# A change to a kernel

A Trainium2 kernel in raw Bass. Each change is traced through the code before it is run; then its result is given, and at the end why.

## The inputs

From the reference program:

~~~python
D_MODEL = 1024
BATCH = 1
SEQ = 512
DEPTH = 1
DEC_BATCH = 8
DEC_SEQ = 1
PAST_LEN = 4096
PAGE_SIZE = 128
D_CONV = D_MODEL
D_POOL = D_MODEL // 2
N_POOL_GROUPS = 4
POOL_GROUP = D_POOL // N_POOL_GROUPS
POOL_OUT_GROUP = D_MODEL // N_POOL_GROUPS
POOL_WINDOWS = (2, 4, 8, 16)
POOL_STATE = max(POOL_WINDOWS) - 1
CONV_WIDTH = 3
D_FF = ((8 * D_MODEL // 3 + 127) // 128) * 128
ALPHA = (2.0 * DEPTH) ** 0.25
BETA = (8.0 * DEPTH) ** -0.25
LN_EPS = 1e-5
SPLITS = [D_CONV, 2 * D_CONV, 3 * D_CONV, 3 * D_CONV + D_POOL, 3 * D_CONV + D_POOL + D_MODEL]
D_IN = 3 * D_CONV + D_POOL + 2 * D_MODEL
kernel_name = "gated_conv_pool_macaron_deepnorm_step"
_drawn_inputs = setup_inputs
def setup_inputs(seed: int = 0) -> dict:
    key = jax.random.key(seed)
    ks = jax.random.split(key, 24)
    f32 = jnp.float32
    nrm = lambda k, shape, s: jax.random.normal(k, shape, f32) * s
    L = DEPTH
    return {
        "x_prompt": nrm(ks[0], (BATCH, SEQ, D_MODEL), 1.0),
        "x_sample": nrm(ks[1], (DEC_BATCH, DEC_SEQ, D_MODEL), 1.0),
        "state_conv": nrm(ks[2], (L, DEC_BATCH, CONV_WIDTH - 1, D_CONV), 1.0),
        "state_pool": nrm(ks[3], (L, DEC_BATCH, POOL_STATE, D_POOL), 1.0),
        "ln1_g": 1.0 + nrm(ks[4], (L, D_MODEL), 0.02),
        "ln1_b": nrm(ks[5], (L, D_MODEL), 0.02),
        "ffn1_wg": nrm(ks[6], (L, D_MODEL, D_FF), D_MODEL ** -0.5),
        "ffn1_wu": nrm(ks[7], (L, D_MODEL, D_FF), D_MODEL ** -0.5),
        "ffn1_wd": nrm(ks[8], (L, D_FF, D_MODEL), BETA * D_FF ** -0.5),
        "w_in": nrm(ks[9], (L, D_MODEL, D_IN), D_MODEL ** -0.5),
        "conv_w": nrm(ks[10], (L, CONV_WIDTH, D_CONV), CONV_WIDTH ** -0.5),
        "pool_w": nrm(ks[11], (L, N_POOL_GROUPS, POOL_GROUP, POOL_OUT_GROUP), POOL_GROUP ** -0.5),
        "pool_scale": 1.0 + nrm(ks[12], (L, D_MODEL), 0.02),
        "w_out": nrm(ks[13], (L, D_MODEL, D_MODEL), BETA * D_MODEL ** -0.5),
        "ln2_g": 1.0 + nrm(ks[14], (L, D_MODEL), 0.02),
        "ln2_b": nrm(ks[15], (L, D_MODEL), 0.02),
        "ffn2_wg": nrm(ks[16], (L, D_MODEL, D_FF), D_MODEL ** -0.5),
        "ffn2_wu": nrm(ks[17], (L, D_MODEL, D_FF), D_MODEL ** -0.5),
        "ffn2_wd": nrm(ks[18], (L, D_FF, D_MODEL), BETA * D_FF ** -0.5),
        "ln3_g": 1.0 + nrm(ks[19], (L, D_MODEL), 0.02),
        "ln3_b": nrm(ks[20], (L, D_MODEL), 0.02),
    }
def setup_inputs(seed=0):
    import zlib
    import numpy as np
    out = dict(_drawn_inputs(seed))
    spreads = {}
    factors = {'pool_scale': 8.0, 'ln2_g': 2.842, 'ln2_b': 2.844, 'ln3_g': 2.834, 'ln3_b': 2.948}
    for name, (base, spread) in spreads.items():
        noise = np.random.default_rng([zlib.crc32(name.encode()), seed]).standard_normal(out[name].shape)
        drawn = base * np.exp(spread * noise) if base else spread * noise
        out[name] = __import__('jax').numpy.asarray(drawn.astype(out[name].dtype))
    for name, factor in factors.items():
        out[name] = (out[name] * factor).astype(out[name].dtype)
    return out
~~~

## The kernel

This version passes the check below. Parts that the changes do not touch are left out, as marked.

~~~python
from contextlib import ExitStack
import concourse.bass as bass
from concourse import mybir
ALU = mybir.AluOpType
ACT = mybir.ActivationFunctionType
AX_X = mybir.AxisListType.X
F32 = mybir.dt.float32
F32R = mybir.dt.float32r
P = 128
LN_EPS = 1e-5
POOL_WINDOWS = (2, 4, 8, 16)
BLOCKS = 8
# ... lines 13 to 20 left out
def build(nc, x_prompt, x_sample, state_conv, state_pool, ln1_g, ln1_b, ffn1_wg, ffn1_wu, ffn1_wd,
# ... lines 22 to 31 left out
    H = N // 2
    HB = T - H
    K = D // P
# ... lines 35 to 43 left out
    UNITS = [None]
# ... lines 45 to 50 left out
    MIX = [None, ("BP", 0), ("GG", 0), ("CH", 1), ("GB", 1), ("PP", 1), ("CH", 2), ("GB", 2), ("GG", 1), ("CH", 3),
# ... lines 52 to 54 left out
    WINDOWS_IN, Q_IN, POOL_LOAD = {2: 1, 6: 2, 13: 3}, {3: 1, 8: 2, 14: 3}, {2: 0, 4: 1, 7: 2, 14: 3}
    MU = len(MIX) - 1
    MIX_BEHIND = {3: (0, 1), 4: (2,), 7: (3,)}
    MIXING = 2
# ... lines 59 to 61 left out
    NEXT = {0: MIXING, 1: 1}
# ... lines 63 to 66 left out
    CLOSING = [4, 4, 4]
    EARLY = [K - c for c in CLOSING]
# ... lines 69 to 79 left out
    with ExitStack() as ctx:
# ... lines 81 to 113 left out
        up_sum = temps[:, 0:2 * H]
# ... lines 115 to 181 left out
        def bank(pair, h):
            return ps[:, 2 * pair + h, 0:H]
# ... lines 184 to 233 left out
        q_taken = sem("q_taken")
        u_taken = sem("u_taken")
        out_done = sem("out_done")
        class Ffn:
            def __init__(self, n):
# ... lines 239 to 241 left out
                self.hid_made = sem(f"hid_made{n}")
# ... lines 243 to 249 left out
        class Norm:
            def __init__(self, n):
# ... lines 252 to 255 left out
                self.centred = sem(f"centred{n}")
# ... lines 257 to 260 left out
                self.chain = sem(f"chain{n}")
# ... lines 262 to 270 left out
        norm = [Norm(1), Norm(2), Norm(3)]
# ... lines 272 to 296 left out
        tails_copied = sem("tails_copied")
# ... lines 298 to 301 left out
        M_MADE = {}
# ... lines 303 to 312 left out
        number = {}
# ... lines 314 to 359 left out
        RING, FIRST, MIXED, SECOND, LAST = ((wh, wl, raw), (first_hi, first_lo, first_raw), (mixed_hi, mixed_lo, mixed_raw),
# ... lines 361 to 386 left out
        def open_place(what, j, where, free_after):
            area[what], slot[what] = where, 2 * j
            free[what] = free_after
            landing(what, SLOTS + (4 if where is LAST else 5 if where is LATE else j))
            split_next(what)
        def unit_no(n, p):
            return UNITS_BEFORE[n] + p
        def up_no(n, p):
            ups = sum(u[0] == "up" for u in UNITS[1:])
            before = {0: 0, MIXING: ups, 1: ups + MU}[n]
            return before + (p if n == MIXING else sum(u[0] == "up" for u in UNITS[1:p + 1]))
# ... lines 398 to 410 left out
        for n in range(2):
            for p in range(2, NU + 1):
                unit_place(n, p)
            for d in range(K):
# ... lines 415 to 418 left out
                for j in MIX_BEHIND.get(d, ()) if n == 0 else ():
                    open_place(("mix", j), j, MIXED, number[0, "P7", NU])
            if n == 0:
                for p in range(1, MU + 1):
                    unit_place(MIXING, p)
                for d in range(K):
                    if d != APART:
                        chunk_place(("out", d), CHUNK_AT[d], 2)
                    else:
                        open_place(("out", d), 0, LAST, number[MIXING, "P7", MU])
# ... lines 429 to 436 stand in the diff
        def block_of(what, k):
# ... lines 438 to 452 left out
        MID_NO = {}
# ... lines 454 to 484 left out
        def _(sp):
# ... lines 486 to 497 left out
            def load_pool_weights(g):
                if g:
                    sp.wait_ge(w_used, number["pool", g - 1, 1])
                else:
                    sp.wait_ge(norm[0].ready, K)
# ... lines 503 to 584 left out
        def _(pool):
# ... lines 586 to 594 left out
            def split(what):
                pool.wait_ge(hi_ready, hi_no[what])
                lo, raw_, hi = held(LO, what), held(RAW, what), held(HI, what).bitcast(F32)
                if in_halves(what):
                    nc.gpsimd.tensor_tensor(lo[:, 0:HK, :], raw_[:, 0:HK, :], hi[:, 0:HK, :],
                                            ALU.subtract).then_inc(lo_ready, 1)
                    nc.gpsimd.tensor_tensor(lo[:, HK:, :], raw_[:, HK:, :], hi[:, HK:, :],
                                            ALU.subtract).then_inc(lo_ready, 1)
                    return
                nc.gpsimd.tensor_tensor(lo, raw_, hi, ALU.subtract).then_inc(lo_ready, 1)
            def split_unit(n, p):
                pool.wait_ge(hi_ready, hi_no[n, p])
                if p == 3 and n != MIXING:
                    pool.wait_ge(t13_made, unit_no(n, p))
                else:
                    pool.wait_ge(t4_made, unit_no(n, p))
                for name in ("B11", "B21", "B22"):
                    if name == "B21":
                        pool.wait_ge(t4_made, unit_no(n, p))
                    s = slot[n, name, p]
                    nc.gpsimd.tensor_tensor(slots(wl_slot, s, n, p), slots(raw_slot, s, n, p),
                                            slots(wh_slot, s, n, p).bitcast(F32), ALU.subtract).then_inc(lo_ready, 1)
            def split_ffn(n, p_first):
                for p in range(p_first, NU + 1):
                    split_unit(n, p)
# ... lines 620 to 625 stand in the diff
                    pool.wait_ge(norm[n].round, 4 * h + kk + 1)
                    nc.gpsimd.tensor_tensor(pair_tiles(xl, kk, h), pair_tiles(x32, kk, h),
                                            pair_tiles(xh, kk, h).bitcast(F32), ALU.subtract).then_inc(norm[n].ready, 1)
# ... lines 629 to 637 stand in the diff
                    pool.wait_ge(w_used, number["pool", g - 1, 1])
                src = pext[:, g % 2, :]
# ... lines 640 to 645 left out
            def q_rest(g):
                pool.wait_ge(q_round, g + 1)
                at = (g + 1) % 2
                nc.gpsimd.tensor_tensor(win_lo[:, at, 0:N], win[:, at, 0:N], qh[:].bitcast(F32),
                                        ALU.subtract).then_inc(q_ready, 1)
# ... lines 651 to 653 left out
            def m_rest(t):
                pool.wait_ge(m_round, t + 1)
                nc.gpsimd.tensor_tensor(ml[:, t, :], ymix[:], mh[:, t, :].bitcast(F32), ALU.subtract).then_inc(m_ready, 1)
# ... lines 657 to 662 left out
            q_rest(0)
            for p in range(1, MU + 1):
                if p < MU:
# ... lines 666 to 691 stand in the diff
            for kk in range(POOL_FROM, K // 2):
                nc.gpsimd.tensor_tensor(pair_tiles(x32, kk, 1), pair_tiles(x32, kk, 1), offset_twice,
                                        ALU.subtract).then_inc(pool_minus, 1)
        @block.scalar
        def _(act):
# ... lines 697 to 701 left out
            def round_unit(n, p):
                for name in ("B11", "B22", "B21"):
                    act.wait_ge(land[slot[n, name, p]], landed[n, name, p])
                s = slice(slot[n, "B11", p], slot[n, "B11", p] + 3)
                copy(slots(wh_slot, s, n, p), slots(raw_slot, s, n, p)).then_inc(hi_ready, 1)
            def round_thirteen(n, p):
                act.wait_ge(t2_made if p > 2 else t13_made, unit_no(n, p))
                if p > 2 and free[n, "T1", p]:
                    act.wait_ge(w_used, max(free[n, "T1", p], free[n, "T3", p]))
                copy(thirteen(wh_slot, n, p), thirteen_whole(n, p)).then_inc(t13_round, 1)
            def round_twenty_four(n, p):
                act.wait_ge(t4_made, unit_no(n, p))
                copy(twenty_four(wh_slot, n, p), twenty_four(raw_slot, n, p)).then_inc(t24_round, 1)
# ... lines 715 to 738 left out
            def square_tile(n, m, t=None, h=None):
                s = norm[n]
                act.wait_ge(s.centred, m + 1)
                if m == 0:
                    nc.scalar.activation(square_sum, x32[:, 0, :], ACT.Square).then_inc(s.squared, 1)
                    return
                if m >= 2:
                    act.wait_ge(s.q_sum, m - 1)
                if h is None:
                    nc.scalar.activation(square, x32[:, m, :], ACT.Square).then_inc(s.squared, 1)
                else:
                    nc.scalar.activation(half(square, h), half(x32[:, t, :], h), ACT.Square).then_inc(s.squared, 1)
# ... lines 751 to 756 left out
            def ffn_steps(n):
                s = ffn[n]
                def gate_opened(f):
                    act.wait_ge(w_used, number[n, "open", 2 * f])
                    nc.scalar.activation(two(gate[f]), pair_of(2 * f), ACT.Silu).then_inc(s.gate_on, 1)
                def hid_up(f, pair):
                    act.wait_ge(s.hid_made, f + 1)
                    if f == 0:
                        act.wait_ge(w_used, number[n, "open", 3])
# ... lines 766 to 777 left out
                def round_mid(f):
                    if f not in MID_NO:
                        return
                    act.wait_ge(s.mid_made, MID_NO[f])
                    i = (f - GROUP_AT[group_of(f)]) // 2
                    if f % 2:
                        ins = copy(mid_hi[:, :, i, :], mid32[:, :, i, :])
                    if f % 2 == 0 or i == 0:
                        ins = copy(half(xh[:, i, :], 1), fourth_whole(i))
                    ins.then_inc(s.mid_round, 1)
                def second_gate(p):
                    act.wait_ge(w_used, number[n, "Q4", p])
                    x_bank = bank((p + 1) % 2, 1)
                    nc.scalar.activation(x_bank, x_bank, ACT.Silu).then_inc(s.on2, 1)
                def unit_steps(p):
                    was = UNITS[p - 1] or ("open", 1)
                    no = up_no(n, p)
                    x_bank, z_bank = bank((p + 1) % 2, 1), bank(2, (p + 1) % 2)
                    down = UNITS[p][0] == "down"
                    def keep(out, in_, product, taken):
                        if down:
                            return
                        act.wait_ge(w_used, number[n, product, p])
# ... lines 801 to 810 left out
                    keep(first_q, z_bank, "Q5", q_taken)
                    if was[0] == "up":
                        second_gate(p - 1)
                    if 1 < p < NU:
                        round_thirteen(n, p + 1)
                    elif p == NU:
                        round_chunk((n, "down", 1))
                    if was[0] == "up":
                        hid_up(was[1], p % 2)
# ... lines 820 to 829 stand in the diff
                        nc.scalar.activation(bank((p + 1) % 2, 0), gate_sum, ACT.Silu).then_inc(s.on1, 1)
                round_form(n, 0)
                if n == 0:
                    parameters()
                    round_thirteen(n, 1)
# ... lines 835 to 850 left out
                round_chunk((n, "down", 4))
                if n == 0:
                    round_chunk(("mix", 2))
                round_chunk((n, "down", 5))
                square_tile(2 * n, 0)
# ... lines 856 to 863 stand in the diff
                act.wait_ge(y_turned, t + 1)
                for side in range(2):
                    copy(yrow[:, t, side * 512:(side + 1) * 512], ps[:, ROW_BANK[t][side], :]).then_inc(y_copied[0], 1)
            def norm_steps(n, last=False):
                s = norm[n]
                first = EARLY[n]
# ... lines 870 to 874 left out
                for h in range(1 if last else 2):
                    act.wait_ge(s.chain, (4, 8 + 6)[h])
# ... lines 877 to 881 left out
                    for kk in range(K // 2):
# ... lines 883 to 891 left out
                        if not last:
                            act.wait_ge(s.biased, 4 * h + kk + 1)
# ... lines 894 to 899 stand in the diff
                row_copies_of(0)
                act.wait_ge(s.chain, 8 + 6)
# ... lines 902 to 910 left out
                    nc.scalar.activation(v, v, ACT.Identity, bias=b, scale=g).then_inc(s.biased, 1)
# ... lines 912 to 920 stand in the diff
                    act.wait_ge(q_made, g - 1)
# ... lines 922 to 937 left out
            def first_tap(t):
                act.wait_ge(u_made, t + 1)
                if t:
                    act.wait_ge(m_ready, t)
                else:
                    act.wait_ge(pads_made, 3)
                copy(utail[:, t, 0:CS], uext[:, T:T + 2])
                copy(utail[:, t, CS:CS + NS], usmp[:, :, CS])
                act.wait_ge(states_copied, t + 1)
                w0 = par[:, 7 * K + t:7 * K + t + 1]
                nc.scalar.activation(ymix[:, T:N], usmp[:, :, 0], ACT.Copy, scale=w0)
                nc.scalar.activation(ymix[:, 0:T], uext[:, 0:T], ACT.Copy, scale=w0).then_inc(tap_made, 1)
# ... lines 950 to 952 left out
            def mixed_first(u):
                kind, t = MIX[u]
                q = (u + 1) % 2
                if kind in ("GG", "GB"):
                    act.wait_ge(w_used, number[MIXING, "Q4", u])
                    nc.scalar.activation(bank(q, 1), bank(q, 1), ACT.Sigmoid).then_inc(sig_second, 1)
                if kind == "GG":
                    act.wait_ge(u_taken, up_no(MIXING, u))
                    act.wait_ge(q_taken, up_no(MIXING, u))
                    nc.scalar.activation(up_sum, up_sum, ACT.Sigmoid).then_inc(sig_sum, 1)
                elif kind == "BP":
                    act.wait_ge(u_taken, up_no(MIXING, u))
                    act.wait_ge(q_taken, up_no(MIXING, u))
                    copy_p(1, half(up_sum, 0), half(up_sum, 1))
                elif kind == "PP":
                    act.wait_ge(w_used, number[MIXING, "Q4", u])
                    act.wait_ge(p_taken, up_no(MIXING, u))
                    copy_p(2, bank(q, 0), bank(q, 1))
                    act.wait_ge(u_taken, up_no(MIXING, u))
                    act.wait_ge(q_taken, up_no(MIXING, u))
                    copy_p(3, half(up_sum, 0), half(up_sum, 1))
                elif kind == "CH":
                    conv_states(t)
            def mix_unit(p):
                no = up_no(MIXING, p)
                x_bank, z_bank = bank((p + 1) % 2, 1), bank(2, (p + 1) % 2)
                def keep(out, in_, product, taken):
# ... lines 980 to 992 stand in the diff
                if p == 1:
                    round_q(0)
                elif p < MU:
                    round_thirteen(MIXING, p + 1)
# ... lines 997 to 1010 left out
                if p in POOLED:
                    g, j = POOLED[p]
                    act.wait_ge(w_used, number["pool", g, j])
# ... lines 1014 to 1025 left out
            act.wait_ge(w_used, number["mix", 0])
            copy_p(0, bank(0, 0), bank(0, 1))
            act.wait_ge(w_used, number["mix", 1])
# ... lines 1029 to 1035 stand in the diff
            round_chunk(("out", 3))
            round_m(K - 1)
            round_chunk(("out", 4))
            round_chunk(("out", 5))
            for t in range(EARLY[1]):
                square_tile(1, t)
                if t < 3:
                    round_chunk((1, "open", t))
                else:
# ... lines 1045 to 1050 stand in the diff
                        copied.on(copy(utrow[:, b * 512:(b + 1) * 512], ps[0:CS + NS, 6 + b, :]))
                    copied.on(copy(ptrow[:], ps[0:PS + NS, 4, :]))
                    act.wait_ge(tails_copied, 3)
                    act.dma_start(conv_prompt[0, 0], utrow[0:CS, :]).then_inc(tails_out, 16)
# ... lines 1055 to 1063 stand in the diff
            ffn_steps(1)
            norm_steps(2, last=True)
# ... lines 1066 to 1070 left out
        def _(dve):
# ... lines 1072 to 1106 left out
            def weight_sums(n, p):
# ... lines 1108 to 1124 left out
            def t_two(n, p):
                b22, t2 = slot[n, "B22", p], slot[n, "T2", p]
                no, whole = unit_no(n, p), thirteen_whole(n, p)
                dve.wait_ge(t13_made, no)
                if free[n, "T2", p]:
                    dve.wait_ge(w_used, free[n, "T2", p])
                tt(slots(raw_slot, t2, n, p), whole[:, 0, :], slots(raw_slot, b22, n, p), ALU.add).then_inc(t2_made, 1)
            def last_sum(n, p):
                b21, t2, t4 = (slot[n, name, p] for name in ("B21", "T2", "T4"))
                no = unit_no(n, p)
                dve.wait_ge(t2_made, no)
                dve.wait_ge(land[b21], landed[n, "B21", p])
                if free[n, "T4", p]:
                    dve.wait_ge(w_used, free[n, "T4", p])
                tt(slots(raw_slot, t4, n, p), slots(raw_slot, t2, n, p), slots(raw_slot, b21, n, p),
                   ALU.add).then_inc(t4_made, 1)
            def rest_thirteen(n, p):
                dve.wait_ge(t2_made, unit_no(n, p))
                dve.wait_ge(t13_round, unit_no(n, p))
                tt(thirteen(wl_slot, n, p), thirteen_whole(n, p), thirteen(wh_slot, n, p).bitcast(F32),
                   ALU.subtract).then_inc(t13_ready, 1)
            def rest_twenty_four(n, p):
                dve.wait_ge(t24_round, unit_no(n, p))
                tt(twenty_four(wl_slot, n, p), twenty_four(raw_slot, n, p), twenty_four(wh_slot, n, p).bitcast(F32),
                   ALU.subtract).then_inc(t24_ready, 1)
# ... lines 1150 to 1158 left out
            def form_rest(n, i):
                dve.wait_ge(form_round, FORMS_BEFORE[n] + i + 1)
                whole, hi, lo = form_of_stage[n]
                tt(lo[:, i, :], whole[:, i, :], hi[:, i, :].bitcast(F32), ALU.subtract).then_inc(form_ready, 1)
            def up_steps(n):
                s = ffn[n]
                def hid_opened(f):
                    dve.wait_ge(s.gate_on, f + 1)
                    dve.wait_ge(w_used, number[n, "open", 2 * f + 1])
                    tt(pair_of(2 * f + 1), two(gate[f]), pair_of(2 * f + 1), ALU.mult).then_inc(s.hid_made, 1)
                def hid_rest(f, pair):
# ... lines 1170 to 1184 left out
                def fourth_sum(f, pair):
                    ins = tt(fourth_whole((f - GROUP_AT[group_of(f)]) // 2), bank(pair, 0), even32[:, 1, :], ALU.subtract)
                    ins.then_inc(s.mid_made if f in MID_NO else s.mid_step, 1)
                    if f not in MID_NO:
                        step.n += 1
                def mid_sums(f, pair):
                    i = (f - GROUP_AT[group_of(f)]) // 2
                    dve.wait_ge(s.hid_round, f + 1)
                    if f % 2 == 0:
                        fourth_sum(f, pair)
                        return
                    if i:
                        dve.wait_ge(s.mid_made, MID_NO[f - 1])
                    else:
                        dve.wait_ge(s.mid_step, step.n)
                    first = step.on(stt(mid32[:, 1, i, :], fourth_whole(i), -1.0, bank(pair, 1), ALU.mult, ALU.subtract))
                    step.on(tt(mid32[:, 0, i, :], even32[:, 1, :], bank(pair, 1), ALU.subtract))
                    assert step.n == STEP_NO[f]
                    dve.wait_ge(s.mid_step, first)
                    tt(mid32[:, 2, i, :], mid32[:, 1, i, :], bank(pair, 0), ALU.add).then_inc(s.mid_made, 1)
                def mid_rest(f):
                    i = (f - GROUP_AT[group_of(f)]) // 2
                    dve.wait_ge(s.mid_round, MID_NO[f])
# ... lines 1208 to 1212 left out
                def gate_first(p):
                    dve.wait_ge(w_used, number[n, "P2", p])
                    dve.wait_ge(kept, 3 * up_no(n, p) - 2)
                    tt(gate_sum, first_p, bank((p + 1) % 2, 0), ALU.add).then_inc(p_taken, 1)
                def up_first(p):
                    dve.wait_ge(w_used, number[n, "Q3", p])
                    dve.wait_ge(kept, 3 * up_no(n, p))
                    tt(half(up_sum, 0), bank(2, (p + 1) % 2), first_u, ALU.subtract).then_inc(u_taken, 1)
                def up_second(p):
                    dve.wait_ge(w_used, number[n, "P7", p])
                    dve.wait_ge(kept, 3 * up_no(n, p) - 1)
                    tt(half(up_sum, 1), first_q, bank((p + 1) % 2, 1), ALU.subtract).then_inc(q_taken, 1)
                def hid_pair(p):
                    f = UNITS[p][1]
                    dve.wait_ge(s.on1, f - 1)
                    dve.wait_ge(s.on2, f - 1)
                    dve.wait_ge(u_taken, up_no(n, p))
                    dve.wait_ge(q_taken, up_no(n, p))
                    both = pair_of((p + 1) % 2)
                    tt(both, two(up_sum), both, ALU.mult).then_inc(s.hid_made, 1)
# ... lines 1233 to 1236 left out
                def down_add(name, p):
# ... lines 1238 to 1243 left out
                    dve.wait_ge(w_used, number[n, name, p])
# ... lines 1245 to 1248 left out
                    else:
                        dve.wait_ge(s.part, part_no["Q4", UNITS.index(("down", g - 1, K // 2 - 1))])
# ... lines 1251 to 1255 left out
                def mid_rests(f):
                    if f - 1 in MID_NO:
                        mid_rest(f - 1)
# ... lines 1259 to 1285 stand in the diff
                    hid_rest(f, pair)
                    if group_of(f) < LAST_GROUP:
                        mid_sums(f, pair)
                    gate_first(p)
                    up_first(p)
                    if first_down(p + 1):
                        up_second(p)
                        mid_rests(f)
# ... lines 1294 to 1326 left out
                def up_after_down(p):
                    weight_sums(n, p + 1)
                    t_two(n, p + 1)
                    down_add("Q4", p - 1)
                    last_sum(n, p + 1)
                    rest_thirteen(n, p + 1)
                    gate_first(p)
                    up_first(p)
                    rest_twenty_four(n, p + 1)
# ... lines 1336 to 1341 stand in the diff
                        down_after_down(p)
                    elif UNITS[p - 1][0] == "down":
# ... lines 1344 to 1346 left out
                if n == 1:
                    weight_sums(n, 2)
                    t_two(n, 2)
                    dve.wait_ge(norm[1].biased, 8)
# ... lines 1351 to 1376 left out
            def residual_free(n):
                dve.wait_ge(x_ready, 1 + K) if n == 0 else dve.wait_ge(norm[n - 1].ready, K)
            def norm_steps(n, taken, pairs, last=False):
# ... lines 1380 to 1387 left out
                tt(y, y, pair_of(2), ALU.subtract).then_inc(s.centred, 1)
# ... lines 1389 to 1391 left out
                def add(m, c, h=None):
                    n_added = m - 1
                    part = (lambda a: a) if h is None else (lambda a: half(a, h))
                    dve.wait_ge(s.centred, m + 1)
# ... lines 1396 to 1402 left out
                first = EARLY[n]
                for t in range(1, first):
                    dve.wait_ge(w_used, taken(t))
                    dve.wait_ge(s.shifted, t)
# ... lines 1407 to 1417 stand in the diff
                        if h == 0:
# ... lines 1419 to 1423 left out
                        tt(y, y, bank(i, h), ALU.add).then_inc(s.centred, 1)
                        if not (h == 1 and i == CLOSING[n] - 1):
                            add(first + CLOSING[n] * h + i, y, h)
                def statistics(h):
                    link = Signal(s.chain)
                    link.n = 8 * h
# ... lines 1430 to 1437 stand in the diff
                    then(tt(var, mean, mean, ALU.mult))
# ... lines 1439 to 1480 left out
            norm_steps(0, lambda t: number[0, "down", t], DOWN_PAIR)
# ... lines 1482 to 1485 left out
            def pooled_q(g):
                w, src, q32 = POOL_WINDOWS[g], win[:, g % 2, :], win[:, (g + 1) % 2, 0:N]
                whole, samples = pext[:, g % 2, :], psmp_of[g % 2]
                dve.wait_ge(p_copied, g + 1)
                then(nc.vector.tensor_reduce(sampsum[:], samples[:, :, PS + 1 - w:PS + 1], AX_X, ALU.add))
                dve.wait_ge(win_made, sum(range(1, g + 2)))
                then(tt(first[:, 0:w - 1], src[:, 16:16 + w - 1], rcount[:, 0:w - 1], ALU.mult))
                link.on(stt(q32[:, w - 1:T], src[:, 16 + w - 1:WP], 1.0 / w, whole[:, 16 + w - 1:WP],
                            ALU.mult, ALU.subtract))
                then(stt(q32[:, T:N], sampsum[:], 1.0 / w, samples[:, :, PS], ALU.mult, ALU.subtract))
                tt(q32[:, 0:w - 1], first[:, 0:w - 1], whole[:, 16:16 + w - 1], ALU.subtract).then_inc(q_made, 1)
            def products_u(t, by_banks, by_rows):
                if t:
                    dve.wait_ge(tap_made, t)
                first_half, second_half = by_banks
                link.on(tt(uext[:, 2:2 + H], by_rows[:, 0:H], first_half, ALU.mult))
                then(tt(usmp[:, :, CS], by_rows[:, T:N], second_half[:, HB:H], ALU.mult))
                tt(uext[:, 2 + H:2 + T], by_rows[:, H:T], second_half[:, 0:HB], ALU.mult).then_inc(u_made, 1)
# ... lines 1504 to 1514 left out
            def kept_first(p):
                dve.wait_ge(w_used, number[MIXING, "P2", p])
                dve.wait_ge(kept, 3 * up_no(MIXING, p) - 2)
                y_bank = bank((p + 1) % 2, 0)
                tt(y_bank, first_p, y_bank, ALU.add).then_inc(p_taken, 1)
            def sum_first(p):
                dve.wait_ge(w_used, number[MIXING, "Q3", p])
                dve.wait_ge(kept, 3 * up_no(MIXING, p))
                tt(half(up_sum, 0), bank(2, (p + 1) % 2), first_u, ALU.subtract).then_inc(u_taken, 1)
            def sum_second(p):
                dve.wait_ge(w_used, number[MIXING, "P7", p])
                dve.wait_ge(kept, 3 * up_no(MIXING, p) - 1)
                tt(half(up_sum, 1), first_q, bank((p + 1) % 2, 1), ALU.subtract).then_inc(q_taken, 1)
            def scale_of(t):
                return par[:, 6 * K + t:6 * K + t + 1]
            def mixed_first(u):
                kind, t = MIX[u]
                pair = pair_of((u + 1) % 2)
                dve.wait_ge(w_used, number[MIXING, "Q4", u])
                dve.wait_ge(p_taken, up_no(MIXING, u))
                dve.wait_ge(u_taken, up_no(MIXING, u))
                dve.wait_ge(q_taken, up_no(MIXING, u))
# ... lines 1537 to 1551 left out
            def mixed_second(u):
# ... lines 1553 to 1563 left out
                elif kind == "GG":
                    dve.wait_ge(sig_sum, t + 1)
# ... lines 1566 to 1573 stand in the diff
                dve.wait_ge(conv_made, 1)
                dve.wait_ge(c_copied, 2)
# ... lines 1576 to 1584 stand in the diff
                    last_sum(MIXING, p + 1)
                mixed_first(p - 1)
                if p < MU:
                    rest_thirteen(MIXING, p + 1)
                mixed_second(p - 1)
                if p in Q_IN:
                    pooled_q(Q_IN[p])
# ... lines 1592 to 1595 left out
                if p < MU:
                    rest_twenty_four(MIXING, p + 1)
            weight_sums(MIXING, 2)
            t_two(MIXING, 2)
            dve.wait_ge(norm[0].biased, 8)
            form_sums(MIXING)
# ... lines 1602 to 1610 stand in the diff
            sum_second(MU)
            mixed_first(MU)
            mixed_second(MU)
            dve.wait_ge(m_made, K)
            residual_free(1)
            norm_steps(1, lambda t: number["out", t], (0, 3, 0, 1))
            dve.wait_ge(tails_out, 64)
            up_steps(1)
            norm_steps(2, lambda t: number[1, "down", t], DOWN_PAIR, last=True)
# ... lines 1620 to 1623 left out
        def _(pe):
# ... lines 1625 to 1662 left out
            def first_opening():
# ... lines 1664 to 1672 left out
                for j in range(2):
# ... lines 1674 to 1677 left out
                    pe.wait_ge(hi_ready, hi_no[0, "open", j])
                    one_pass(j, HI, xh, each=lambda k: pe.wait_ge(x_round[k % 2], k // 2 + 1 + k % 2))
                    pe.wait_ge(lo_ready, lo_no[0, "open", j])
# ... lines 1681 to 1687 left out
            def opening(chunks, n, sums_at):
# ... lines 1689 to 1692 left out
                def lo_products(j, h):
                    for k in range(K):
                        if j == 0 and k % 2 == 0:
                            pe.wait_ge(norm[n].ready, 4 * h + k // 2 + 1)
# ... lines 1697 to 1706 left out
                for h in range(2):
                    for k in range(K):
                        if k % 2 == 0:
                            pe.wait_ge(norm[n].round, 4 * h + k // 2 + 1)
# ... lines 1711 to 1749 left out
            def spread(n, h, column, pair, ready):
                s = norm[n]
                pe.wait_ge(s.chain, ready)
# ... lines 1753 to 1777 left out
            def ffn_steps(n):
# ... lines 1779 to 1798 left out
                def fourth(p):
                    pe.wait_ge(t24_ready, unit_no(n, p))
                    if UNITS[p][0] == "up":
                        pe.wait_ge(q_taken, up_no(n, p))
                    else:
                        pe.wait_ge(s.part, part_no["P7", p])
# ... lines 1805 to 1831 left out
                def unit(p):
                    q, no = (p + 1) % 2, unit_no(n, p)
                    y_bank, x_bank, z_bank = bank(q, 0), bank(q, 1), bank(2, q)
                    down = UNITS[p][0] == "down"
# ... lines 1836 to 1880 left out
                def down_tiles():
                    nk = GROUPS[-1]
                    pe.wait_ge(lo_ready, lo_no[n, "down", 0])
# ... lines 1884 to 1887 left out
                    pe.wait_ge(lo_ready, lo_no[n, "down", 1])
# ... lines 1889 to 1891 left out
                        done(run_both(DOWN_PAIR[d], [tile(d, nk - 1)], start=False), n, "down", d)
                    for d in range(2, EARLY[2 * n]):
                        pe.wait_ge(lo_ready, lo_no[n, "down", d])
# ... lines 1895 to 1897 left out
                        elif d == 3:
                            pe.wait_ge(norm[2 * n].turn, 1)
                        done(run_both(DOWN_PAIR[d], tiles), n, "down", d)
# ... lines 1901 to 1903 left out
                def pair_free(i):
                    if i == 2:
                        pe.wait_ge(norm[2 * n].shifted, K - 1)
                    else:
                        pe.wait_ge(norm[2 * n].centred, (2, 3, None, 4)[i])
# ... lines 1909 to 1942 left out
            def mix_units():
# ... lines 1944 to 1952 left out
                def fourth(p):
                    pe.wait_ge(t24_ready, unit_no(MIXING, p))
                    pe.wait_ge(q_taken, up_no(MIXING, p))
# ... lines 1956 to 1991 left out
                def unit(p):
# ... lines 1993 to 2003 left out
                    elif p > 2:
                        pe.wait_ge(u_taken, up_no(MIXING, p - 2))
# ... lines 2006 to 2043 left out
            for d in range(2, EARLY[1]):
                if d == 2:
                    pe.wait_ge(norm[1].turn, 1)
# ... lines 2047 to 2049 left out
                tiles = m_tiles(d, range(K))
                if d == 2:
# ... lines 2052 to 2058 stand in the diff
                        nc.tensor.transpose(ps[0:PS + NS, 4, g * P:(g + 1) * P], ptail_of[g], ident[:])
                    for t in range(K):
# ... lines 2061 to 2070 stand in the diff
            def to_rows(t, k):
                bank_at, cols = ROW_BANK[t][k // 4], slice((k % 4) * P, (k % 4 + 1) * P)
                return nc.tensor.transpose(ps[:, bank_at, cols], x32[:, k, t * P:(t + 1) * P], ident[:])
            assert ROWS_A == 2
            pe.wait_ge(norm[2].biased, 4)
            pe.wait_ge(norm[2].centred, K + CLOSING[2] - 1)
# ... lines 2077 to 2089 left out
            for k in range(K):
                pe.wait_ge(norm[2].biased, 4 + k + 1)
# ... lines 2092 to 2096 left out
            pe.wait_ge(norm[2].biased, 4 + K + 1)
# ... lines 2098 to 2122 left out
~~~

## The check

Each version is built for the chip and then run in the instruction-level simulator with its race detector on. The run must end, and the outputs must be finite and agree with the reference within bounds. A version can fail by a data race, a semaphore race, a deadlock, NaN or inf, wrong values, a read of memory that it has not written, or a refusal by the build. The simulator fills memory that was never written with NaN and refuses most reads of bytes that still belong to an earlier tile. The race detector takes semaphore waits and drains, with what follows from them, as order. Queue order serves between TensorE's matmuls and transposes, except in the row-tile case below; on another engine it does not order a compute instruction's write after an earlier compute instruction's read, whatever the distance. It also counts as data races, when nothing orders them, two engines on one PSUM bank and 32-partition quadrant, reads included; two matmuls from different row tiles of one tiling mode into one bank and quadrant; and two Pool instructions in which different Q7 cores both read or both write the same 16 partitions, the cores being counted from each operand's start partition. A wait on an engine's compute instruction covers its earlier compute instructions. Most reads of SBUF or PSUM bytes last written under another tensor's name are refused, padding included.

## Change 1, to the kernel above

~~~diff
--- before.py
+++ after.py
@@ -429,8 +429,8 @@
                     if d == APART - 1:
                         for j in range(3):
                             open_place((1, "open", j), j, SECOND, number[MIXING, "P7", MU])
+                open_place((1, "open", 3), 3, SECOND, number[MIXING, "P7", MU])
                 unit_place(1, 1)
-                open_place((1, "open", 3), 3, SECOND, number[MIXING, "P7", MU])
         def held(part, what):
             return area[what][part][:, slot[what] * HK:slot[what] * HK + size_of(what), :]
         HI, LO, RAW = 0, 1, 2
@@ -620,6 +620,8 @@
                 for d in range(K):
                     split((n, "down", d))
                     for j in MIX_BEHIND.get(d, ()) if n == 0 else ():
+                        if j == 3:
+                            pool.wait_ge(norm[0].chain, 8)
                         split(("mix", j))
             def x_lo(n, h):
                 for kk in range(K // 2):
@@ -629,9 +631,9 @@
             for j in range(4):
                 split((0, "open", j))
             split_ffn(0, 1)
+            x_lo(0, 0)
             split_unit(MIXING, 1)
-            for h in range(2):
-                x_lo(0, h)
+            x_lo(0, 1)
             def window_sums(g):
                 pool.wait_ge(p_copied, g + 1)
                 if g:
@@ -666,26 +668,27 @@
                     split_unit(MIXING, p + 1)
                 else:
                     split(("out", 0))
-                if p in M_MADE:
-                    m_rest(M_MADE[p])
                 if p in WINDOWS_IN:
                     window_sums(WINDOWS_IN[p])
                 if p in Q_IN:
+                    q_rest(Q_IN[p])
                     pool_weights_rest(Q_IN[p])
-                    q_rest(Q_IN[p])
-            for d in range(1, 4):
-                split(("out", d))
+                if p in M_MADE:
+                    m_rest(M_MADE[p])
+            pool.wait_ge(q_taken, up_no(MIXING, MU))
+            split(("out", 1))
+            split(("out", 2))
             m_rest(K - 1)
-            for d in range(4, K):
+            for d in range(3, K):
                 split(("out", d))
                 if d == APART - 1:
                     for j in range(3):
                         split((1, "open", j))
-            split_unit(1, 1)
             pool.wait_ge(norm[1].chain, 8)
             split((1, "open", 3))
-            for h in range(2):
-                x_lo(1, h)
+            x_lo(1, 0)
+            split_unit(1, 1)
+            x_lo(1, 1)
             split_ffn(1, 2)
             pool.wait_ge(norm[2].offset, 2)
             pool.wait_ge(norm[2].chain, 8 + 10)
@@ -820,10 +823,13 @@
                     keep(first_u, x_bank, "P6", u_taken)
                     if p == 1:
                         hid_up(0, 1)
-                        hid_up(1, 3)
                     if p < NU:
                         round_twenty_four(n, p + 1)
-                    if was[0] != "down":
+                    if p == 1:
+                        hid_up(1, 3)
+                    elif p == 2:
+                        round_mid(1)
+                    if p > 1 and was[0] != "down":
                         round_mid(was[1])
                     if not down:
                         act.wait_ge(p_taken, no)
@@ -856,8 +862,8 @@
                 round_chunk((n, "down", 6))
                 square_tile(2 * n, 1)
                 square_tile(2 * n, 2)
+                square_tile(2 * n, 3)
                 round_chunk((n, "down", 7))
-                square_tile(2 * n, 3)
                 if n == 0:
                     round_chunk(("mix", 3))
             def row_copies_of(t):
@@ -894,6 +900,10 @@
                             copy(pair_tiles(xh, kk, h), pair_tiles(x32, kk, h)).then_inc(s.round, 1)
                     if last:
                         square_halves(1, BETWEEN[n].get(K // 2, ()))
+                    elif h == 0:
+                        round_unit(NEXT[n], 1)
+                        round_thirteen(NEXT[n], 1)
+                        round_twenty_four(NEXT[n], 1)
                 if not last:
                     nc.scalar.activation(warm[:], ones_mean[:, 0:1], ACT.Sigmoid if n == 0 else ACT.Silu)
                     return
@@ -912,9 +922,6 @@
                 act.wait_ge(s.biased, K // 2 + K)
                 copy(sample_cols[:].rearrange("p (k b) -> p k b", k=K), x32[:, :, T:N]).then_inc(s.biased, 1)
             ffn_steps(0)
-            round_unit(MIXING, 1)
-            round_thirteen(MIXING, 1)
-            round_twenty_four(MIXING, 1)
             norm_steps(0)
             def copy_p(g, first_half, second_half):
                 if g > 1:
@@ -980,13 +987,16 @@
                     act.wait_ge(w_used, number[MIXING, product, p])
                     act.wait_ge(taken, no - 1)
                     copy(out, in_).then_inc(kept, 1)
+                if p == 1:
+                    round_unit(MIXING, 2)
                 keep(first_p, x_bank, "P1", p_taken)
-                if p < MU:
+                if p == 1:
+                    round_thirteen(MIXING, 2)
+                    first_tap(0)
+                elif p < MU:
                     round_unit(MIXING, p + 1)
                 else:
                     round_chunk(("out", 0))
-                if p == 1:
-                    round_thirteen(MIXING, 2)
                 keep(first_q, z_bank, "Q5", q_taken)
                 if p > 1:
                     mixed_first(p - 1)
@@ -1029,7 +1039,6 @@
             copy(two(up_sum), pair_of(1)).then_inc(c_copied, 1)
             act.wait_ge(w_used, number["mix", 3])
             nc.scalar.activation(two(yp[:, 1, :]), pair_of(3), ACT.Sigmoid).then_inc(c_copied, 1)
-            first_tap(0)
             for p in range(1, MU + 1):
                 mix_unit(p)
             mixed_first(MU)
@@ -1045,6 +1054,7 @@
                     round_chunk(("out", 7))
                 if t == 2:
                     round_chunk(("out", 6))
+                elif t == 3:
                     act.wait_ge(tails_turned, 1)
                     copied = Signal(tails_copied)
                     for b in range(2):
@@ -1055,9 +1065,6 @@
                     act.dma_start(conv_sample[0, :, CS - 1, :], utrow[CS:CS + NS, :]).then_inc(tails_out, 16)
                     act.dma_start(pool_prompt[0, 0], ptrow[0:PS, :]).then_inc(tails_out, 16)
                     act.dma_start(pool_sample[0, :, PS - 1, :], ptrow[PS:PS + NS, :]).then_inc(tails_out, 16)
-            round_unit(1, 1)
-            round_thirteen(1, 1)
-            round_twenty_four(1, 1)
             round_chunk((1, "open", 3))
             norm_steps(1)
             act.wait_ge(tails_out, 64)
@@ -1259,27 +1266,39 @@
                     mid_rest(f)
                 def first_unit():
                     hid_opened(0)
+                    hid_opened(1)
                     mid_sums(0, 1)
                     hid_rest(0, 1)
+                    dve.wait_ge(s.hid_made, 2)
+                    gate_first(1)
+                    up_first(1)
                     rest_thirteen(n, 2)
-                    hid_opened(1)
+                    up_second(1)
                     rest_twenty_four(n, 2)
                     mid_sums(1, 3)
                     hid_rest(1, 3)
-                    gate_first(1)
-                    up_first(1)
+                def second_unit():
+                    hid_pair(1)
+                    weight_sums(n, 3)
+                    hid_rest(2, 0)
+                    mid_sums(2, 0)
+                    t_two(n, 3)
+                    last_sum(n, 3)
+                    rest_thirteen(n, 3)
+                    gate_first(2)
+                    up_first(2)
+                    rest_twenty_four(n, 3)
+                    mid_rests(1)
                 def up_after_up(p):
                     f, pair = UNITS[p - 1][1], p % 2
                     up_second(p - 1)
                     if p < NU:
                         weight_sums(n, p + 1)
-                    if p > 2 and f in MID_NO and f % 2 == 0:
+                    if f in MID_NO and f % 2 == 0:
                         mid_rests(f - 1)
                     if p < NU:
                         t_two(n, p + 1)
                         last_sum(n, p + 1)
-                    if p == 2:
-                        mid_rests(f - 1)
                     hid_pair(p - 1)
                     if p < NU:
                         rest_thirteen(n, p + 1)
@@ -1336,6 +1355,8 @@
                 def unit_steps(p):
                     if p == 1:
                         first_unit()
+                    elif p == 2:
+                        second_unit()
                     elif first_down(p):
                         first_of_down(p)
                     elif UNITS[p][0] == "down":
@@ -1407,11 +1428,6 @@
                     y = two(x32[:, t, :])
                     tt(y, y, pair_of(pairs[t]), ALU.add).then_inc(s.centred, 1)
                     add(t, x32[:, t, :])
-                    if not last and t == 2:
-                        weight_sums(NEXT[n], 1)
-                    elif not last and t == 3:
-                        t_two(NEXT[n], 1)
-                        last_sum(NEXT[n], 1)
                 def tile_halves(h, tiles):
                     for i in tiles:
                         t = first + i
@@ -1430,8 +1446,13 @@
                     def then(ins):
                         dve.wait_ge(s.chain, link.on(ins))
                     mean, mean_square, var, t, r = means[:, 0:4], means[:, 4:8], variance[:], newton[:], root[:]
+                    if h == 1 and not last:
+                        weight_sums(NEXT[n], 1)
                     dve.wait_ge(s.stats, h + 1)
                     then(copy(means[:], ps[0:HQ, h, 0:8]))
+                    if h == 1 and not last:
+                        t_two(NEXT[n], 1)
+                        last_sum(NEXT[n], 1)
                     if h == 1:
                         dve.wait_ge(s.stats, 3)
                         then(tt(mean, mean, ps[0:HQ, LAST_SUMS[n][0], 0:4], ALU.add))
@@ -1566,8 +1587,6 @@
                     dve.wait_ge(yp_copied, 2 * t + 2)
                     then(stt(yp[:, 1, :], yp[:, 1, :], scale_of(2 * t + 1), up_sum, ALU.mult, ALU.mult))
             def first_mix_unit():
-                products_u(0, (bank(2, 0), bank(2, 1)), up_sum)
-                pooled_q(0)
                 rest_thirteen(MIXING, 2)
                 last_sum(MIXING, 2)
                 other_taps(0)
@@ -1576,9 +1595,10 @@
                 tt(ymix[:], ymix[:], yp[:, 1, :], ALU.mult).then_inc(b_taken, 1)
                 kept_first(1)
                 sum_first(1)
-                rest_twenty_four(MIXING, 2)
             def mix_unit(p):
                 sum_second(p - 1)
+                if p == 2:
+                    rest_twenty_four(MIXING, 2)
                 if p < MU:
                     weight_sums(MIXING, p + 1)
                     t_two(MIXING, p + 1)
@@ -1602,9 +1622,11 @@
             form_rest(MIXING, 0)
             form_rest(MIXING, 1)
             form_rest(MIXING, 2)
-            form_rest(MIXING, 3)
             dve.wait_ge(c_copied, 1)
             dve.wait_ge(w_used, number["mix", 2])
+            products_u(0, (bank(2, 0), bank(2, 1)), up_sum)
+            pooled_q(0)
+            form_rest(MIXING, 3)
             first_mix_unit()
             for p in range(2, MU + 1):
                 mix_unit(p)
@@ -2052,7 +2074,7 @@
                     pe.wait_ge(u_taken, up_no(MIXING, MU))
                     tiles.insert(4, lambda: shift_sums(1))
                 done(run_both(d % 2, tiles), "out", d)
-                if d == 2:
+                if d == 3:
                     pe.wait_ge(norm[1].shifted, K - 1)
                     pe.wait_ge(norm[1].centred, 2)
                     for g in range(G):
@@ -2061,10 +2083,14 @@
                         ins = nc.tensor.transpose(ps[0:CS + NS, 6 + t // 4, (t % 4) * P:(t % 4 + 1) * P],
                                                   utail[:, t, :], ident[:])
                     ins.then_inc(tails_turned, 1)
-            pe.wait_ge(tails_copied, 3)
+            def out_pair_free(i):
+                if i < 2:
+                    pe.wait_ge(norm[1].centred, EARLY[1] - 1 + i)
+                elif i == 2:
+                    pe.wait_ge(tails_copied, 3)
             closing(1, [("out", d) for d in range(EARLY[1], K)],
                     lambda what, h: [(block_of(what, k), half(mh[:, k, :], h), half(ml[:, k, :], h)) for k in range(K)],
-                    lambda i: pe.wait_ge(norm[1].centred, EARLY[1] - 1 + i) if i < 2 else None,
+                    out_pair_free,
                     ((0, 7), (1, 5)))
             opening([(1, "open", j) for j in range(4)], 1, (1, 3, 7))
             ffn_steps(1)
~~~

### Trace

1. Hunks in order.
- Place table: `open_place((1, "open", 3), ...)` moves ahead of `unit_place(1, 1)`; this renumbers split counts.
- Pool `split_ffn`: adds `pool.wait_ge(norm[0].chain, 8)` before `split(("mix", 3))`.
- Pool: `x_lo(0, 0)` moves before `split_unit(MIXING, 1)`; `x_lo(1, 0)` before `split_unit(1, 1)`; `q_rest`, `m_rest` and the `("out", d)` splits are reordered, with a `q_taken` wait.
- ACT `unit_steps`: for p = 1 `hid_up(1, 3)` follows `round_twenty_four`; `round_mid(1)` moves from p = 1 to p = 2.
- ACT: `square_tile(2 * n, 3)` moves before the `("down", 7)` rounding; the next stage's unit 1 is rounded inside `norm_steps` at h = 0.
- ACT mixer: `round_unit(MIXING, 2)`, `round_thirteen(MIXING, 2)` and `first_tap(0)` move; the tail copies move from t = 2 to t = 3.
- DVE `first_unit` is reordered and gains `up_second(1)`; a new `second_unit` replaces `up_after_up(2)`.
- DVE norm: `weight_sums`, `t_two`, `last_sum` for the next unit 1 move into `statistics(1)`.
- DVE mixer: `products_u(0, ...)`, `pooled_q(0)`, `form_rest(MIXING, 3)` and `rest_twenty_four(MIXING, 2)` move.
- PE: tail transposes move from d = 2 to d = 3; the `tails_copied` wait moves into `out_pair_free(2)`.

2. Place table and split order. The table now gives `(1, "open", 3)` and then unit `(1, 1)`. ACT runs `round_chunk((1, "open", 3))` and then `norm_steps(1)`, which rounds unit 1. Pool runs `split((1, "open", 3))`, `x_lo(1, 0)`, `split_unit(1, 1)`. Both queues use the table's new order, so the counts agree. The load order itself is in left-out lines.

3. The `chain` wait on Pool. With `MIX_BEHIND = {3: (0, 1), 4: (2,), 7: (3,)}`, j = 3 falls at d = 7, after `split((n, "down", 7))`. Could `chain` 8 depend on that mix split? `link.n = 8 * h` starts half 1 at 8, so half 0 supplies the first 8 links. Half 0's statistics need the down tiles, whose splits precede the wait. The printed lines show no cycle here.

4. Moved norm sums. ACT at h = 0 rounds `NEXT[n]`'s unit 1, which waits for `t13_made` and `t4_made`. DVE posts those in `statistics(1)`. Does `statistics(1)` need something ACT does afterwards? It waits for `s.stats` 2 and 3. Stats for half 1 come from PE sums over squares, and ACT's squaring for half 1 is partly in left-out lines (`BETWEEN`). This one stays open for lack of printed lines.

5. DVE `first_unit`. ACT in unit 1 keeps P1, Q5 and P6, then runs `hid_up(0, 1)`, `round_twenty_four(n, 2)` and `hid_up(1, 3)`. DVE's `mid_sums(0, 1)` needs `hid_round` 1, which follows from `hid_up(0, 1)`. `gate_first(1)` and `up_first(1)` need `kept` counts posted before `hid_up(0, 1)`. `up_second(1)` needs P7 of unit 1 and `kept` for Q5, also posted. `mid_sums(1, 3)` waits for `hid_round` 2, and the ACT instructions ahead of `hid_up(1, 3)` need `t4_made` 2, made before the FFN body for n = 1 and in left-out lines for n = 0. No cycle is visible in this function.

6. `even32` under the new order. `mid_sums(1, 3)` reads `even32[:, 1, :]`. Could ACT's `hid_up(2, 0)` overwrite it too early? `hid_up(2, ...)` waits for `hid_made` 3, which DVE posts in `hid_pair(1)`, issued after `mid_sums(1, 3)`. A wait on a DVE instruction covers its earlier ones, so the read is ordered.

7. DVE `second_unit`, unit 2. Its queue order is: `hid_pair(1)`, `weight_sums(n, 3)`, `hid_rest(2, 0)`, `mid_sums(2, 0)`, `t_two(n, 3)`, `last_sum(n, 3)`, and so on. `mid_sums(2, 0)` begins `dve.wait_ge(s.hid_round, f + 1)`, that is `hid_round >= 3`. `t_two(n, 3)` ends `.then_inc(t2_made, 1)` and comes only after that wait.

8. ACT unit 2, same instant. The order is `keep(first_q, z_bank, "Q5", q_taken)`; then `if was[0] == "up": second_gate(p - 1)`; then `if 1 < p < NU: round_thirteen(n, p + 1)`; then `hid_up(was[1], p % 2)`. With p = 2, `second_unit` itself handles unit 3, so NU is at least 3 and `round_thirteen(n, 3)` is issued. It begins `act.wait_ge(t2_made if p > 2 else t13_made, unit_no(n, p))`. Here p = 3 > 2, so ACT waits for `t2_made >= unit_no(n, 3)`.

9. Is there another source of that `t2_made` count? The printed increment is in `t_two`, one per unit. `unit_no(n, 3)` is one more than unit 2's number, and unit 3's `t_two` is called only in `second_unit`, behind `mid_sums(2, 0)`. `weight_sums` is partly left out, but `t_two` and `last_sum` treat `t2_made` as reaching unit p through `t_two` alone; `last_sum(n, 3)` waits on the same count right after it.

10. Is there another source of `hid_round` 3? The body of `hid_up` is left out after its wait `act.wait_ge(s.hid_made, f + 1)`, but f = 2's rounded hidden tile needs `hid_made` 3 and `hid_up` is the printed step that takes it. For f = 2 the call is `hid_up(was[1], p % 2)` with `was = UNITS[1]`, f = 2, pair 0, matching `hid_rest(2, 0)`. It stands behind `round_thirteen(n, 3)` on ACT's queue. The earlier `hid_up(0, 1)` and `hid_up(1, 3)` supply counts 1 and 2.

11. The resulting cycle: ACT stands at `round_thirteen(n, 3)` for `t2_made`, which DVE posts in `t_two(n, 3)`. DVE stands before it in `mid_sums(2, 0)`, or already in `hid_rest(2, 0)`, for `hid_round` 3. ACT posts that in `hid_up(2, 0)`, behind `round_thirteen(n, 3)`. The Trainium skill on PSUM states that the ScalarE and VectorE queues are strict FIFO, so neither can pass its waiting instruction. As a cross-check, the removed p = 2 path through `up_after_up` issued `t_two` and `last_sum` before `hid_pair`, and `up_after_up(p)` for later units still has that order, ahead of `hid_rest` and `mid_sums`. There ACT's wait is met first.

12. Mixer, briefly. `first_tap(0)` now runs in `mix_unit(1)` after `round_thirteen(MIXING, 2)` and waits for `u_made` 1, which DVE posts in `products_u(0, ...)` before `first_mix_unit`. `products_u` reads banks 4 and 5 with no wait printed beyond `"mix", 2` and `c_copied` 1, the latter covering `copy(two(up_sum), pair_of(1))`. No fault closes here.

13. Tail path. PE transposes into banks 6, 7 and 4 at d = 3, after `norm[1].shifted` K - 1 and `centred` 2; ACT copies at t = 3 after `tails_turned`. `out_pair_free(2)` waits for `tails_copied` 3 before reuse. This part lies long after the first FFN's unit 2.

14. Weighing. The cycle in step 11 is met in the first FFN (n = 0) at unit 2, on every schedule, because it depends only on queue order and on printed waits. The other open place, step 4, lies later in execution. No race or bad read was found ahead of it. The forecast is that ACT and DVE wait on each other for ever in unit 2 of the first FFN, and the run does not end.

Verdict before the run: it deadlocks (chance of passing: 4 in 100).

### Result

The version deadlocked.

~~~text
DeadlockException: Deadlock detected!
simulate(): machine quiescent with 33 timeline(s) still parked — deadlock:
  core 0 I-1526: parked on SemWait { wait: SyncWait { sync_type: semaphore, id: 134, ant_name: Some("t2_made"), wait_mode: sem_ge_imm, wait_value: Some(3), wait_reg: None }, receive_overhead_ns: 4 }
  core 0 I-3708: parked on SemWait { wait: SyncWait { sync_type: semaphore, id: 153, ant_name: Some("hid_round1"), wait_mode: sem_ge_imm, wait_value: Some(3), wait_reg: None }, receive_overhead_ns: 7 }
  core 0 I-7638: parked on SemWait { wait: SyncWait { sync_type: semaphore, id: 144, ant_name: Some("kept"), wait_mode: sem_ge_imm, wait_value: Some(6), wait_reg: None }, receive_overhead_ns: 29 }
[cut]
~~~

## Trying a fix

Step 11 found this. The message's `t2_made` wait for 3 is ACT's `round_thirteen(n, 3)`, and `hid_round1` for 3 is DVE's in `second_unit`; `kept` for 6 likely waits on ACT behind them. The message is cut. `t_two` must precede `hid_rest(2, 0)` for both FFNs.

~~~diff
--- before.py
+++ after.py
@@ -1281,8 +1281,8 @@
                     hid_pair(1)
                     weight_sums(n, 3)
+                    t_two(n, 3)
+                    last_sum(n, 3)
                     hid_rest(2, 0)
                     mid_sums(2, 0)
-                    t_two(n, 3)
-                    last_sum(n, 3)
                     rest_thirteen(n, 3)
                     gate_first(2)
~~~

DVE now posts `t2_made` 3 and `t4_made` 3 before it waits for `hid_round` 3, so ACT passes `round_thirteen(n, 3)` and reaches `hid_up(2, 0)`. `hid_pair(1)` needs only `on1` and `on2` 1, posted earlier. The `mid_made` order stays. The moved norm sums of step 4 and the tail copies were never reached and may hide a second fault, which is the main risk. Chance of passing: 77 in 100.

The patched version passed the check.

The pass confirms that the cycle is gone, and on the simulator that the moved norm sums and tail copies hide no second fault; no chip run was made. The patch cures it. `hid_rest(2, 0)` and `mid_sums(2, 0)` give up only their place ahead of `t_two(n, 3)` and `last_sum(n, 3)`, and still stand ahead of `rest_thirteen(n, 3)`. By the printed lines `last_sum(n, 3)` need not have moved. That `t_two` "must precede `hid_rest(2, 0)`" guesses at left-out lines. "Needs only" omits the waits for `u_taken` and `q_taken`.

## Why change 1 failed

The deciding rule is from the Trainium skill's PSUM page: ScalarE and VectorE queues are strict FIFO, so two queues that each wait for an increment behind the other's wait never move. Before the change, the p = 2 path of `up_after_up` issued `t_two(n, 3)` before any step that waits for the rounding of hidden tile 2. By the same rule a chip would hang as well (not run).

The trace in hindsight. The forecast was right. Steps 7 to 11 decided it, and they hold. Step 10 rested on left-out lines: the body of `hid_up` after its first wait, with the increment of `hid_round`, is not printed; the parked instructions agree with the inference, and the patched version's pass bears it out. Step 14 therefore overstates in saying that the cycle depends only on queue order and on printed waits. Steps 2, 3, 4, 5, 9 and 12 also leaned on left-out lines. In step 5 the count `t4_made` 2 is right for n = 0 alone: `round_twenty_four(1, 2)` waits for `unit_no(1, 2)`, which counts the units before it too, and the `last_sum(1, 2)` that would post it is not printed. The doubt of step 4, about `statistics(1)`, is met later than the deadlock, so the failing run does not settle it; the patched version keeps those lines and settles it for the simulator. The trace named no second fault, and the patched version showed none.

To carry over. When a step that posts an increment for another engine is moved behind a wait on that engine's own output, list both queues in issue order. Check that the two waits do not each stand ahead of the increment that the other one needs; one of them alone standing so closes no cycle between the two.
